# A change to a kernel

A Trainium2 kernel in raw Bass. Each change is traced through the code before it is run; then its result is given, and at the end why.

## The inputs

From the reference program:

~~~python
D_MODEL = 1024
BATCH = 1
SEQ = 256
DEPTH = 2
HEAD_DIM = 64
NSA_HEADS = 8
NSA_KV_HEADS = 2
NSA_GROUP = NSA_HEADS // NSA_KV_HEADS
NSA_WIDTH = NSA_HEADS * HEAD_DIM
KV_WIDTH = NSA_KV_HEADS * HEAD_DIM
CMP_LEN = 32
CMP_STRIDE = 16
CMP_HIDDEN = 2 * HEAD_DIM
SEL_BLOCK = 64
N_SELECT = 16
WINDOW = 512
Q_BLOCK = 128
MASK_VALUE = -1e30
SEL_FORCE = 1e6
CONV_WIDTH = 256
CONV_K = 3
HGRN_HEADS = 4
HGRN_WIDTH = HGRN_HEADS * HEAD_DIM
HGRN_CHUNK = 64
LB_FLOOR = 1e-30
MIX_WIDTH = NSA_WIDTH + CONV_WIDTH + HGRN_WIDTH
ROPE_THETA = 10000.0
MEM_LEN = 256
CROSS_HEADS = 4
CROSS_WIDTH = CROSS_HEADS * HEAD_DIM
N_GROUPS = 4
EXPERTS_PER_GROUP = 8
N_EXPERTS = N_GROUPS * EXPERTS_PER_GROUP
EXPERT_TOP_K = 2
D_EXPERT = 512
RMS_EPS = 1e-6
IN_SIZES = (NSA_WIDTH, KV_WIDTH, KV_WIDTH, KV_WIDTH, KV_WIDTH, KV_WIDTH, KV_WIDTH, NSA_HEADS * 3,
            CONV_WIDTH, CONV_WIDTH, CONV_WIDTH, HGRN_WIDTH, HGRN_WIDTH, HGRN_WIDTH, HGRN_WIDTH)
IN_WIDTH = sum(IN_SIZES)
def setup_inputs(seed: int = 0) -> dict:
    key = jax.random.key(seed)
    ks = jax.random.split(key, 24)
    f32 = jnp.float32
    def nrm(k, shape, scale):
        return jax.random.normal(k, shape, f32) * scale
    def gain(k, shape):
        return 1.0 + 0.1 * jax.random.normal(k, shape, f32)
    D = D_MODEL
    return {
        'x': nrm(ks[0], (BATCH, SEQ, D), 1.0),
        'mem': nrm(ks[1], (BATCH, MEM_LEN, D), 1.0),
        'w_in': nrm(ks[2], (DEPTH, D, IN_WIDTH), D ** -0.5),
        'conv_w': nrm(ks[3], (DEPTH, CONV_K, CONV_WIDTH), CONV_K ** -0.5),
        'cmp_pe': nrm(ks[4], (DEPTH, 2, CMP_LEN, HEAD_DIM), 0.02),
        'cmp_w1': nrm(ks[5], (DEPTH, 2, CMP_LEN * HEAD_DIM, CMP_HIDDEN), (CMP_LEN * HEAD_DIM) ** -0.5),
        'cmp_w2': nrm(ks[6], (DEPTH, 2, CMP_HIDDEN, HEAD_DIM), CMP_HIDDEN ** -0.5),
        'hgrn_lb_logits': nrm(ks[7], (DEPTH, HGRN_WIDTH), 1.0),
        'hgrn_norm': gain(ks[8], (DEPTH, HGRN_WIDTH)),
        'w_out': nrm(ks[9], (DEPTH, MIX_WIDTH, D), MIX_WIDTH ** -0.5),
        'cross_wq': nrm(ks[10], (DEPTH, D, CROSS_WIDTH), D ** -0.5),
        'cross_wkv': nrm(ks[11], (DEPTH, D, 2 * CROSS_WIDTH), D ** -0.5),
        'cross_wo': nrm(ks[12], (DEPTH, CROSS_WIDTH, D), CROSS_WIDTH ** -0.5),
        'router_group_w': nrm(ks[13], (DEPTH, D, N_GROUPS), D ** -0.5),
        'router_group_b': nrm(ks[14], (DEPTH, N_GROUPS), 0.01),
        'router_expert_w': nrm(ks[15], (DEPTH, D, N_EXPERTS), D ** -0.5),
        'router_expert_b': nrm(ks[16], (DEPTH, N_EXPERTS), 0.01),
        'expert_w_gate_up': nrm(ks[17], (DEPTH, N_EXPERTS, D, 2 * D_EXPERT), D ** -0.5),
        'expert_w_down': nrm(ks[18], (DEPTH, N_EXPERTS, D_EXPERT, D), D_EXPERT ** -0.5),
        'norm_mix': gain(ks[19], (DEPTH, D)),
        'norm_cross': gain(ks[20], (DEPTH, D)),
        'norm_mem': gain(ks[21], (DEPTH, D)),
        'norm_ffn': gain(ks[22], (DEPTH, D)),
        'norm_final': gain(ks[23], (D,)),
    }
def setup_inputs(seed=0):
    import zlib
    import numpy as np
    out = dict(_drawn_inputs(seed))
    spreads = {}
    factors = {'cmp_pe': 2.998, 'router_group_b': 4.522}
    for name, (base, spread) in spreads.items():
        noise = np.random.default_rng([zlib.crc32(name.encode()), seed]).standard_normal(out[name].shape)
        drawn = base * np.exp(spread * noise) if base else spread * noise
        out[name] = jnp.asarray(drawn.astype(out[name].dtype))
    for name, factor in factors.items():
        out[name] = (out[name] * factor).astype(out[name].dtype)
    return out
~~~

## The kernel

This version passes the check below. Parts that the changes do not touch are left out, as marked.

~~~python
from contextlib import ExitStack
import concourse.bass as bass
from concourse import mybir
F32 = mybir.dt.float32
BF16 = mybir.dt.bfloat16
U8 = mybir.dt.uint8
I32 = mybir.dt.int32
ALU = mybir.AluOpType
ACT = mybir.ActivationFunctionType
AX = mybir.AxisListType.X
P = 128
D = 1024
EPS = 1e-6
LB_FLOOR = 1e-30
# ... lines 15 to 24 left out
HALVES = [1, 2, 4, 8, 16, 32, 64]
GROUPS = [(br, tt, i, n) for tt, heads in enumerate((((0, 4),), ((0, 2), (2, 2)))) for br in ("sel", "win")
          for i, n in heads]
NN = len(GROUPS)
GROUPS += [("cross", tt, 0, 2) for tt in range(2)]
NG = len(GROUPS)
USES = {
    0: ["xT1", "dg_0", "lv1_0", "lv2_0", "lv4_0", "lv8_0", "cc", "lv16_0", "lv32_0", "ch", "lv64_0", "off_0",
# ... lines 33 to 45 stand in the diff
N_UNITS = 12
# ... lines 47 to 53 stand in the diff
def flat(ap):
    names = "abc"[:len(ap.shape) - 1]
    return ap if len(names) == 1 else ap.rearrange(f"p {' '.join(names)} -> p ({' '.join(names)})")
def hymba(nc, L, x, mem, w_units, w_gu, w_dn, norm_final,
          params, lb_logits, consts, masks, out):
    T = 256
    DEPTH = L
    E = w_gu.shape[1]
    PAIRS = E // 2
    MAXP = T // SLOTS
    NPAR = params.shape[2]
    ctx = ExitStack()
    with ctx:
        def sb(name, shape, dt=F32):
            return ctx.enter_context(nc.sbuf_tensor(name, shape, dt))
        def sem(name):
            return ctx.enter_context(nc.semaphore(name))
        banks = [ctx.enter_context(nc.psum_tensor(f"bank{b}", [P, 512], F32)) for b in range(8)]
        h = sb("h", [P, 2, 1024])
        memT = sb("memT", [P, 8, 256])
        xnT = sb("xnT", [P, 8, 256])
        xhat = sb("xhat", [P, 2, 1024])
        cst = sb("cst", [P, consts.shape[1]])
        cbf = sb("cbf", [P, 544], BF16)
        chosen_b = sb("chosen_b", [P, 2, 32], BF16)
        lvmask = sb("lvmask", [P, 8, 128], U8)
        par = sb("par", [P, DEPTH, NPAR])
        lb_in = sb("lb_in", [P, DEPTH, 2])
        lbf = sb("lbf", [P, DEPTH, 2])
        oml = sb("oml", [P, DEPTH, 2])
        small = sb("small", [P, 254])
# ... lines 85 to 89 left out
        ring = sb("ring", [P, 3, 4096])
        share = sb("share", [P, 12288])
        rest = sb("rest", [P, 4352])
        ident = cst[:, 0:128]
        perm = cst[:, 128:256]
        tri = cst[:, 256:384]
        ones = cst[:, 384:512]
# ... lines 97 to 119 left out
        def two(ap):
            return ap.rearrange("p (c t) -> p c t", c=2)
# ... lines 122 to 125 left out
        f_, q_, k_ = two(f_b), two(q_b), two(k_b)
        qt_b, kt_b = [qt0_b, qt1_b], [kt0_b, kt1_b]
        qt, kt = [two(qt0_b), two(qt1_b)], [two(kt0_b), two(kt1_b)]
        a01 = share[:, 4608:5632].rearrange("p (n h t) -> p n h t", n=4, h=2)
        A_ = [t.rearrange("p (h t) -> p h t", h=4) for t in (a0_b, a1_b, ao_b)]
        hi_ = two(hi_b)
        qraw = qraw_b.rearrange("p (i t) -> p i t", i=GRP)
        qrot = qrot_b.rearrange("p (i t) -> p i t", i=GRP)
        kraw, krot = two(kraw_b), two(krot_b)
        v_of = {"sel": two(vv[:, 0:256]), "win": two(vv[:, 256:512])}
        vblk = vblk_b.rearrange("p (i c) -> p i c", i=GRP)
        mask_in = rest[:, 0:1024].rearrange("p (m t) -> p m t", m=8)
# ... lines 138 to 143 stand in the diff
        mem_raw = two(share[:, 0:2048])
        mem_sq = two(share[:, 2048:4096])
        (cvb_b, cvc_b, cvh_b, cvy_b) = cut(rest[:, 0:2048], [512] * 4)
        cv_b, cv_c, cv_h, cv_y = two(cvb_b), two(cvc_b), two(cvh_b), two(cvy_b)
        cv_u = two(rest[:, 2048:2048 + 516])
        memk, memv, cq = [two(rest[:, 2564 + 512 * n:3076 + 512 * n]) for n in range(3)]
        coT = cv_b
        flatx = xnT[:, :, :].rearrange("p k t -> p (k t)")
        def probs(n):
            if n < NN:
                return probs_b if n % 2 else probs_a
            return flatx[:, 0:1024] if n % 2 else rest[:, 1024:2048]
        def pT_of(n):
            return pT if n < NN else flatx[:, 1024:2048]
# ... lines 158 to 161 left out
        cvw = sb("cvw", [P, 6])
        (ssq, rs, hsum, hrs, lbt, cmx, csum, crr) = cut(small[:, 0:92], [2, 2, 8, 8, 24, 16, 16, 16])
# ... lines 164 to 169 stand in the diff
        xg = xg_b.rearrange("p (k s) -> p k s", k=8)
        pm = pm_b.rearrange("p (t e s) -> p t e s", t=2, e=BLOCKS)
# ... lines 172 to 195 left out
        filled = [sem(f"bank{b}_filled") for b in range(8)]
        drained = [sem(f"bank{b}_drained") for b in range(8)]
        efilled_of = [[sem(f"ebank{b}_filled_{l}") for b in range(8)] for l in range(DEPTH)]
        edrained_of = [[sem(f"ebank{b}_drained_{l}") for b in range(8)] for l in range(DEPTH)]
        dloaded = [sem(f"dense{s}_loaded") for s in range(3)]
        eloaded_of = [[sem(f"expert{s}_loaded_{l}") for s in range(6)] for l in range(DEPTH)]
        odd_loaded_of = [[sem(f"odd_expert{s}_loaded_{l}") for s in range(3)] for l in range(DEPTH)]
        vloaded = sem("memory_value_weights_loaded")
        small_read_of = [sem(f"smaller_first_rows_read_{l}") for l in range(DEPTH)]
        half_read_of = [sem(f"gate_up_first_rows_read_{l}") for l in range(DEPTH)]
        events = {}
        def ev(name):
            of = name[0:2] if name in LEVELS_Q or name in LEVELS_K else name
            if of not in events:
                events[of] = sem(of)
            return events[of]
        def nth(name, l):
            for order in (LEVELS_Q, LEVELS_K):
                if name in order:
# ... lines 215 to 221 stand in the diff
        dve_step, pool_step, setup_step = sem("dve_step"), sem("pool_step"), sem("setup_step")
        stepped_of = [sem(f"ranks_stepped_{l}") for l in range(DEPTH)]
        onehot_of = [sem(f"onehot_ready_{l}") for l in range(DEPTH)]
        pg_of = [sem(f"gated_onehot_ready_{l}") for l in range(DEPTH)]
        class Chain:
            def __init__(self, eng, semaphore, base, steps, apart=False):
                self.apart = apart
                self.eng, self.sem, self.base, self.n, self.steps = eng, semaphore, base, 0, steps
            def link(self, ins):
                self.n += 1
                ins.then_inc(self.sem, 1)
                self.eng.wait_ge(self.sem, self.base + self.n)
                if self.apart:
                    alone(self.eng)
            def close(self):
                assert self.n == self.steps, (str(self.sem), self.n, self.steps)
        def alone(eng):
            eng.nop(nofuse=True)
        def bank_free(eng, l, use):
            b, n = PLACE[use]
            eng.wait_ge(drained[b], l * len(USES[b]) + (n + 1))
            return banks[b]
        def bank_done(ins, use):
            ins.then_inc(filled[PLACE[use][0]], 1)
        def bank_full(eng, l, use):
            b, n = PLACE[use]
            eng.wait_ge(filled[b], l * len(USES[b]) + (n + 1))
            return banks[b]
        def bank_drained(ins, use):
            ins.then_inc(drained[PLACE[use][0]], 1)
        def wait_drained(eng, l, use):
            b, n = PLACE[use]
            eng.wait_ge(drained[b], l * len(USES[b]) + (n + 2))
        def unit_view(s, n, c):
            return dense[:, s, 0:n * c].rearrange("p (k c) -> p k c", k=n)
# ... lines 257 to 269 left out
            return slot_of(s), w_dn[l, e] if part == 2 else w_gu[l, e, part]
        block = ctx.enter_context(nc.Block())
# ... lines 272 to 280 stand in the diff
                efilled, half_read, small_read = efilled_of[l], half_read_of[l], small_read_of[l]
                eloaded, odd_loaded = eloaded_of[l], odd_loaded_of[l]
                def load_unit(u):
                    s = u % 3
                    if u >= 3:
                        bank_full(sp, l, LAST_USE[u - 3])
# ... lines 287 to 354 left out
                it = sp.snap(odd_reg, min_val=1, max_val=MAXP * PAIRS)
                other_rows(PAIRS - 1, True, it)
# ... lines 357 to 363 stand in the diff
            sp.wait_ge(s_out, 16)
        @block.tensor
# ... lines 366 to 379 stand in the diff
                half_read, small_read = half_read_of[l], small_read_of[l]
                onehot_ready, pg_ready = onehot_of[l], pg_of[l]
                def wait(name):
                    pe.wait_ge(ev(name), nth(name, l))
# ... lines 384 to 386 left out
                def project_T(out_ap, lhsT_of, src, rhs_cols=slice(0, 256)):
                    for k in range(8):
                        ins = mm(out_ap, lhsT_of(k), src[:, k, rhs_cols], k == 0, k == 7)
                    return ins
# ... lines 391 to 394 left out
                def two_T(use, unit, c0, src):
                    bk = bank_free(pe, l, use)
                    for c in range(2):
                        ins = project_T(bk[:, c * 256:(c + 1) * 256],
                                        lambda k: unit[:, k, c0 + c * P:c0 + (c + 1) * P], src)
                    bank_done(ins, use)
                def two_N(use, unit, c0, c1, src):
# ... lines 402 to 405 left out
                    bank_done(ins, use)
                def turn(prefix, stage, tt, rows=xhat):
                    wait(f"xhat{tt}_{stage}" if rows is xhat else f"h{tt}_{stage}")
                    for j in range(2):
                        bk = bank_free(pe, l, f"{prefix}T{tt * 2 + j}")
                        for d in range(4):
                            k = 4 * j + d
                            ins = pe.transpose(bk[:, d * P:(d + 1) * P], rows[:, tt, k * P:(k + 1) * P], ident)
                        bank_done(ins, f"{prefix}T{tt * 2 + j}")
                if l:
                    for b in (0, 1):
# ... lines 417 to 436 stand in the diff
                    for n in range(4):
                        cols = slice((n // 2) * P, (n // 2 + 1) * P)
                        for half in range(2):
                            ch = slice(half * HD, (half + 1) * HD)
                            ins = mm(bks[half][:, n * P:(n + 1) * P], kk[ch, n % 2, cols], qq[ch, n % 2, cols],
                                     True, True)
                            if n == 3:
                                bank_done(ins, f"{name}_{half}")
# ... lines 445 to 550 left out
                def values(n):
                    wait_drained(pe, l, f"t{n}_0")
# ... lines 553 to 683 left out
                def cross_query(tt):
# ... lines 685 to 687 left out
                    for c in range(2):
                        ins = project_T(bk[:, c * P:(c + 1) * P], lambda k: wq_v[:, k, c * P:(c + 1) * P], xnT,
                                        slice(tt * P, (tt + 1) * P))
                    bank_done(ins, f"cq{tt}")
                def memory_values(tt):
                    w = wkv_v.rearrange("p (k c) -> p k c", k=8)
                    return project_N(banks[7][:, tt * 256:(tt + 1) * 256], w, 0, 256, memG_ring, tt)
                def cross_out(tt):
                    settled(f"xo{tt}")
                    for n in range(2):
                        use = f"co{2 * tt + n}"
                        bank_free(pe, l, use)
                        out_proj(use, 0, 2, 1, coT, tt, lambda k: wo_v[:, k, n * 512:(n + 1) * 512])
# ... lines 701 to 707 stand in the diff
                cross_query(0)
                bank_done(memory_values(1), "memv")
                settled("cq0")
                scores(NN)
                turn("y", "cross", 1)
                cross_query(1)
                turn_probs(NN)
                settled("cq1", "memv")
                scores(NN + 1)
                bank_free(pe, l, "xo0")
                values(NN)
# ... lines 719 to 761 left out
                def pair(t, odd, slot_of):
# ... lines 763 to 825 left out
                    for tt in range(2):
                        for n in range(2):
                            b = (6 if tt == 0 else 4) + n
                            mm(banks[b][:, 0:512], pgT[:, tt * P:(tt + 1) * P], ys[:, n * 512:(n + 1) * 512],
# ... lines 830 to 833 left out
                n_pairs = npass * PAIRS
        @block.scalar
# ... lines 836 to 849 stand in the diff
                def wait(name):
                    act.wait_ge(ev(name), nth(name, l))
                def drain(use, pairs):
                    bk = bank_full(act, l, use)
                    for out_ap, part, scale in pairs:
                        ins = copy(out_ap, part(bk), scale)
                    return ins
                def squares(stage, tt):
                    return act.activation(xhat[:, tt, :], h[:, tt, :], ACT.Square, accum_out=ssq[:, tt:tt + 1])
                def scale(stage):
                    act.activation(xhat[:, 0, :], h[:, 0, :], ACT.Identity,
                                   scale=rs[:, 0:1]).then_inc(ev("xhat0_" + stage), 1)
# ... lines 862 to 867 left out
                def turned(prefix, gain, tt):
                    bk = bank_full(act, l, f"{prefix}T{2 * tt + 1}")
                    alone(act)
                    for d in range(4):
                        ins = act.activation(xnT[:, 4 + d, tt * P:(tt + 1) * P], bk[:, d * P:(d + 1) * P],
                                             ACT.Identity, scale=pcol(l, gain + 4 + d, 1))
# ... lines 874 to 891 stand in the diff
                bank_drained(drain("ksvs", [(kraw[:, 0, :], lambda b: b[:, 0:256], 1.0),
                                            (vv[:, 0:256], lambda b: b[:, 256:512], 1.0)]), "ksvs")
                bank_drained(drain("q0", [(qraw_b[:, 0:512], whole, 1.0)]), "q0")
                bank_drained(drain("q1", [(qraw_b[:, 512:1024], whole, 1.0)]), "q1")
                bk = bank_full(act, l, "cmph")
                act.activation(cmp_e, bk[:, 0:P], ACT.Exp, scale=-1.0).then_inc(ev("cmp_e"), 1)
                bk = bank_full(act, l, "hidT")
                copy(flat(cmp_hk[:, :, :]), bk[:, 0:64])
                hid_v = bk[:, 64:128].rearrange("p (v c) -> p v c", v=KV)[:, :, 0:NCMP]
                for i in range(GRP):
                    ins = copy(cmp_hv[:, i, :].rearrange("p (v c) -> p v c", v=KV), hid_v)
                bank_drained(ins, "hidT")
                bank_drained(drain("kw", [(kraw[:, 1, :], lambda b: b[:, 0:256], 1.0)]), "kw")
# ... lines 905 to 907 left out
                bank_drained(act.activation(gate[:, :, :], b3[:, :, P:152], ACT.Exp, scale=-1.0), "vwgl")
                def exps(n):
# ... lines 910 to 912 left out
                    for v in range(2):
                        bk = banks[PLACE[f"s{n}_{v}"][0]]
                        for j in range(nh):
                            at = v * 512 + j * nk
                            s = v * nh + j
                            ins = act.activation(probs(n)[:, at:at + nk], bk[:, j * nk:(j + 1) * nk], ACT.Exp,
                                                 bias=att_nb[n % 2][:, s:s + 1], scale=HD ** -0.5,
                                                 accum_out=att_sum[n % 2][:, s:s + 1])
                        bank_drained(ins, f"s{n}_{v}")
                def keep_pT(n):
                    bank_drained(drain(f"t{n}_0", [(pT_of(n)[:, 0:512], whole, 1.0)]), f"t{n}_0")
# ... lines 924 to 927 left out
                bank_drained(drain("cb", [(cvb_b, whole, 1.0)]), "cb")
                bank_drained(drain("cmp_t", [(cmpPT, lambda b: b[:, 0:256], 1.0)]), "cmp_t")
                exps(1)
                keep_pT(0)
                bank_drained(drain("cc", [(cvc_b, whole, 1.0)]), "cc")
# ... lines 933 to 936 left out
                bank_drained(copy(hgr_b, whole(bk)), "hg")
                wait("o_tile0")
                copy(mixT[:, 0:2, 0:P], two(banks[6][:, 0:512])[:, :, 0:P]).then_inc(ev("mix0_heads01"), 1)
                exps(3)
                keep_pT(2)
                bank_drained(drain("ch", [(cvh_b, whole, 1.0)]), "ch")
                exps(4)
                keep_pT(3)
                for half in range(2):
                    use = f"off_{half}"
                    ao = A_[2].rearrange("p (c h) t -> p c h t", h=2)[:, :, half, :]
                    bank_drained(drain(use, [(ao, lambda b: two(b[:, 0:256]), 1.0)]), use)
                bank_drained(drain("hi", [(hi_b, whole, 1.0)]), "hi")
# ... lines 950 to 952 left out
                act.activation(kt0_b, whole(bk), ACT.Square).then_inc(ev("o_squares"), 1)
                keep_pT(5)
                bank_drained(drain("o6", [(mixT[:, 0:2, P:256], lambda b: two(b[:, 0:512])[:, :, P:256], 1.0)]), "o6")
                bk = bank_full(act, l, "hot")
# ... lines 957 to 959 left out
                bank_drained(ins, "hot")
                def keep_queries(tt):
                    bank_drained(drain(f"cq{tt}", [(cq[:, :, tt * P:(tt + 1) * P], lambda b: two(b[:, 0:256]), 1.0)]),
                                 f"cq{tt}")
                norm("cross", 0)
# ... lines 965 to 971 stand in the diff
                keep_pT(NN)
                exps(NN + 1)
                keep_pT(NN + 1)
                bank_drained(drain("xo1", [(coT[:, :, P:256], lambda b: two(b[:, 0:256]), 1.0)]), "xo1")
# ... lines 976 to 979 left out
                for tt in range(2):
                    wait(f"rstd{tt}_ffn")
                    act.activation(xhat[:, tt, :], h[:, tt, :], ACT.Identity,
                                   scale=rs[:, tt:tt + 1]).then_inc(ev(f"xhat{tt}_ffn"), 1)
                wait("route_in")
                act.activation(rexp[:, :, 0:5], rlog[:, :, 0:5], ACT.Exp).then_inc(ev("route_exp"), 1)
# ... lines 986 to 988 left out
                with act.Fori(0, npass * PAIRS) as t:
                    it = t
                    act.wait_ge(efilled[2], it + 1)
                    act.activation(sgate[UP, 0:512], banks[2][0:HD, 0:512], ACT.Silu).then_inc(edrained[2], 1)
                    act.wait_ge(efilled[3], it + 1)
                    act.activation(sgate[UP, 512:768], banks[3][0:HD, 0:256], ACT.Silu).then_inc(edrained[3], 1)
                    act.wait_ge(efilled[6], it * 2 + 1)
                    act.activation(ht_b, banks[6][:, 0:384], ACT.Copy).then_inc(edrained[6], 1)
                    act.wait_ge(efilled[4], it * 2 + 1)
                    act.activation(ys[0:HD, 0:512], banks[4][0:HD, 0:512], ACT.Copy).then_inc(edrained[4], 1)
                    act.wait_ge(efilled[5], it * 2 + 1)
                    for q in (0, 2):
                        ins = act.activation(ys[2 * SLOTS:3 * SLOTS, q * 256:(q + 1) * 256],
                                             banks[5][q * SLOTS:(q + 1) * SLOTS, 0:256], ACT.Copy)
                    ins.then_inc(edrained[5], 1)
                n_pairs = npass * PAIRS
            act.wait_ge(ev("h_mix"), DEPTH + 1)
            for tt in range(2):
                ins = act.activation(xhat[:, tt, :], h[:, tt, :], ACT.Square, accum_out=ssq[:, tt:tt + 1])
            ins.then_inc(ev("squares_final"), 1)
            act.wait_ge(ev("rstd_final"), 1)
            act.activation(xhat[:, 0, :], h[:, 0, :], ACT.Identity, scale=rs[:, 0:1]).then_inc(ev("xhat0_final"), 1)
        @block.gpsimd
        def _(pool):
# ... lines 1013 to 1023 stand in the diff
            for l in range(DEPTH):
                chain = Chain(pool, pool_step, l * POOL_STEPS, POOL_STEPS, apart=True)
                def wait(name):
                    pool.wait_ge(ev(name), nth(name, l))
                    alone(pool)
# ... lines 1029 to 1032 left out
                chain.link(pool.memset(cv_u[:, :, 0:2], 0.0))
                chain.link(pool.memset(g_b, 1.0))
                chain.link(pool.memset(a0_b, 0.0))
# ... lines 1036 to 1043 stand in the diff
                    return halves(g_b, L)[:, :, 0, :]
                wait("f_ready")
                tot_at = {}
# ... lines 1047 to 1055 left out
                for L in HALVES[1:] + [128]:
# ... lines 1057 to 1067 left out
                    if L == 4:
                        wait_drained(pool, l, "q0")
                        wait_drained(pool, l, "q1")
                        tt_(qrot, qraw, cos.unsqueeze(1).broadcast_to([P, GRP, 256]), ALU.mult).then_inc(ev("q_cos"), 1)
                    if L == 8:
                        wait_drained(pool, l, "ksvs")
                        wait_drained(pool, l, "kw")
                        tt_(krot, kraw, cos.unsqueeze(1).broadcast_to([P, 2, 256]), ALU.mult).then_inc(ev("k_cos"), 1)
# ... lines 1076 to 1089 left out
                tt_(flat(mixT[:, 4:6, :]), cvy_b, cvb_b, ALU.mult).then_inc(ev("conv_done"), 1)
                chain.close()
                if l + 1 < DEPTH:
                    pool.wait_ge(pg_of[l], 2)
                    alone(pool)
                    gained(xnT[:, :, :], l + 1).then_inc(ev("memG"), 1)
        @block.vector
        def _(dve):
            V = dve
            MUL, ADD, SUB, MAX, MIN, EQ, GT, LT = (ALU.mult, ALU.add, ALU.subtract, ALU.max, ALU.min, ALU.is_equal,
                                                   ALU.is_gt, ALU.is_lt)
            setup = Chain(dve, setup_step, 0, None)
            def bc(ap, *shape):
                return ap.broadcast_to([P, *shape])
            def inverse_root(link, y, squares, scale):
                n = y.shape[1]
                x, t = root_x[:, 0:n], root_t[:, 0:n]
                link(V.tensor_scalar(x, squares, scale, EPS, MUL, ADD))
                link(V.tensor_scalar(t.bitcast(I32), x.bitcast(I32), 1, None, ALU.logical_shift_right))
                link(V.tensor_scalar(y.bitcast(I32), t.bitcast(I32), -1.0, float(0x5F3759DF), MUL, ADD))
                for step in range(3):
                    link(V.tensor_tensor(t, y, y, MUL))
                    link(V.scalar_tensor_tensor(t, t, -0.5, x, MUL, MUL))
                    ins = V.scalar_tensor_tensor(y, t, 1.5, y, ADD, MUL)
# ... lines 1114 to 1154 stand in the diff
                chain = Chain(dve, dve_step, l * DVE_STEPS, DVE_STEPS)
                link = chain.link
                def wait(name):
                    dve.wait_ge(ev(name), nth(name, l))
# ... lines 1159 to 1161 left out
                def norm(stage, tt):
                    wait(f"squares{tt}_{stage}")
                    own(f"rstd{tt}_{stage}", inverse_root(link, rs[:, tt:tt + 1], ssq[:, tt:tt + 1], 1.0 / D))
# ... lines 1165 to 1167 left out
                def turned(prefix, gain, tt):
                    bk = bank_full(dve, l, f"{prefix}T{2 * tt}")
                    g = bc(pcol(l, gain, 4).unsqueeze(2), 4, P)
                    bank_drained(V.tensor_tensor(xnT[:, 0:4, tt * P:(tt + 1) * P],
                                                 bk[:, 0:512].rearrange("p (d t) -> p d t", d=4), g, MUL),
                                 f"{prefix}T{2 * tt}")
                def add_out(prefix, stage, tt):
                    for n in range(2):
                        use = f"{prefix}{tt * 2 + n}"
                        bk = bank_full(dve, l, use)
                        hh = h[:, tt, n * 512:(n + 1) * 512]
                        bank_drained(V.tensor_tensor(hh, hh, bk[:, 0:512], ADD), use)
# ... lines 1180 to 1182 left out
                def done(name, col):
                    V.memset(scratch[:, col:col + 1], 0.0).then_inc(ev(name), 1)
                done("h_mix", 25)
                wait("squares_mix")
                own("rstd_mix", inverse_root(link, rs, ssq, 1.0 / D))
# ... lines 1188 to 1193 stand in the diff
                link(V.scalar_tensor_tensor(k_b, f_b, 1e37, tmp, MIN, MUL))
                for c in range(2):
                    ins = V.tensor_scalar(f_[:, c, :], two(tmp)[:, c, :], oml[:, l, c:c + 1], lbf[:, l, c:c + 1],
                                          MUL, ADD)
                own("f_ready", ins)
# ... lines 1199 to 1204 stand in the diff
                    if L == 1:
                        wait("tot2")
                    if L < 128:
                        ff = f_b.rearrange("p (n s u) -> p n s u", s=2, u=L)
                        link(V.tensor_tensor(ff[:, :, 1, :], ff[:, :, 1, :],
                                             bc(ff[:, :, 0, L - 1:L], 256 // L, L), MUL))
                def level_mask(name, m):
                    for half in range(2):
                        use = f"{name}_{half}"
                        bk = bank_full(dve, l, use)
# ... lines 1215 to 1217 left out
                        bank_drained(V.copy_predicated(a01[:, :, half, :], bc(lvmask[:, m, :].unsqueeze(1), 4, P),
                                                       bk[:, 0:512].rearrange("p (n t) -> p n t", n=4)), use)
                prev_level = {"lv1": "dg"} | {f"lv{2 * L}": f"lv{L}" for L in HALVES[:-1]}
                def rotate(use, rot, name, last):
                    bk = bank_full(dve, l, use)
                    s = bc(sin.unsqueeze(1), 2, 256)
                    bank_drained(V.tensor_tensor(two(tmp), two(bk[:, 0:512]), s, MUL), use)
# ... lines 1225 to 1240 left out
                def normalise(n):
# ... lines 1242 to 1251 left out
                    V.tensor_tensor(pp, pp, bc(r.unsqueeze(2), 2 * nh, 512 // nh), MUL).then_inc(ev("p_scaled"), 1)
                def keep_pT(n):
                    bk = bank_full(dve, l, f"t{n}_1")
                    bank_drained(V.tensor_copy(pT_of(n)[:, 512:1024], bk[:, 0:512]), f"t{n}_1")
# ... lines 1256 to 1267 left out
                bank_drained(ins, "ckv")
# ... lines 1269 to 1275 left out
                bank_drained(V.memset(scratch[:, 26:27], 0.0), "cmph")
# ... lines 1277 to 1282 left out
                wait_drained(dve, l, "vwgl")
# ... lines 1284 to 1288 left out
                bank_drained(V.tensor_tensor(
# ... lines 1290 to 1297 left out
                for v in range(KV):
# ... lines 1299 to 1301 left out
                    bank_drained(V.tensor_tensor(cp4[:, :, v, :], sc,
# ... lines 1303 to 1321 left out
                V.tensor_tensor(cp, cp, bc(crr.unsqueeze(2), 16, NCMP), MUL).then_inc(ev("cmp_p"), 1)
# ... lines 1323 to 1334 left out
                V.tensor_copy(mixT[:, 2:4, 0:P], two(banks[7][:, 0:512])[:, :, 0:P]).then_inc(ev("mix0_heads23"), 1)
# ... lines 1336 to 1356 left out
                bank_drained(V.tensor_tensor(o_, bk[:, 0:512].rearrange("p (g e) -> p g e", e=HD),
                                             bc(hrs.unsqueeze(2), 8, HD), MUL), "av")
                wait_drained(dve, l, "av")
# ... lines 1360 to 1362 left out
                bank_drained(V.tensor_copy(mixT[:, 2:4, P:256], two(bk[:, 0:512])[:, :, P:256]), "o7")
# ... lines 1364 to 1374 left out
                bank_drained(V.tensor_copy(coT[:, :, 0:P], two(bk[:, 0:256])), "xo0")
# ... lines 1376 to 1389 left out
                bank_drained(ins, "rt")
# ... lines 1391 to 1406 left out
                V.tensor_tensor(chosen_b[:, :, :], r_o1, r_o2, ADD).then_inc(ev("chosen"), 1)
                V.tensor_tensor(rlog[:, :, 0:4], lg, bc(r_mg.unsqueeze(2), 2, 4), SUB)
                V.tensor_tensor(rlog[:, :, 4], r_e2, r_e1, SUB).then_inc(ev("route_in"), 1)
# ... lines 1410 to 1435 left out
                bank_drained(V.tensor_copy(r_cnt, bk[:, 2 * E:3 * E]), "pos")
# ... lines 1437 to 1473 left out
                with dve.Fori(0, npass * PAIRS) as t:
# ... lines 1475 to 1489 left out
                    V.tensor_copy(pgT, banks[7][0:ROWS, 0:256]).then_inc(edrained[7], 1)
                    dve.wait_ge(efilled[4], it * 2 + 1)
                    V.tensor_copy(ys[0:HD, 512:1024], banks[4][UP, 0:512]).then_inc(edrained[4], 1)
# ... lines 1493 to 1497 left out
                    for tt in range(2):
                        for n in range(2):
# ... lines 1500 to 1502 left out
                            V.tensor_tensor(hh, hh, banks[b][:, 0:512], ADD).then_inc(edrained[b], 1)
# ... lines 1504 to 1507 left out
            V.memset(scratch[:, 31:32], 0.0).then_inc(ev("h_mix"), 1)
            dve.wait_ge(s_gain, 16)
            dve.wait_ge(ev("squares_final"), 1)
            inverse_root(setup.link, rs, ssq, 1.0 / D).then_inc(ev("rstd_final"), 1)
# ... lines 1512 to 1516 left out
            V.memset(scratch[:, 32:33], 0.0).then_inc(ev("out_ready"), 1)
def constants():
# ... lines 1519 to 1542 left out
    masks = [s == t] + [(s // (2 * L) == t // (2 * L)) & (s % (2 * L) < L) & (t % (2 * L) >= L) for L in HALVES]
    return f, np.concatenate([np.stack(masks, 1).reshape(P, -1), bf], axis=1).astype(np.float32)
def kernel(**inputs):
# ... lines 1546 to 1550 left out
    L = a["w_in"].shape[0]
# ... lines 1552 to 1559 left out
    params = _np.concatenate([
# ... lines 1561 to 1584 left out
    f, masks = constants()
# ... lines 1586 to 1600 left out
~~~

## The check

Each version is built for the chip and then run in the instruction-level simulator with its race detector on. The run must end, and the outputs must be finite and agree with the reference within bounds. A version can fail by a data race, a semaphore race, a deadlock, NaN or inf, wrong values, a read of memory that it has not written, or a refusal by the build. The simulator fills memory that was never written with NaN and refuses most reads of bytes that still belong to an earlier tile.

## Change 1, to the kernel above

~~~diff
--- before.py
+++ after.py
@@ -33,13 +33,13 @@
         "wo0", "wo2", "yT0", "cq0", "yT2", "co0", "co2", "zT2"],
     1: ["xT2", "dg_1", "lv1_1", "lv2_1", "lv4_1", "cb", "lv8_1", "lv16_1", "hg", "lv32_1", "lv64_1", "off_1", "hi",
         "wo1", "wo3", "yT1", "yT3", "cq1", "co1", "co3", "zT3", "pos"],
-    2: ["memk", "xT3", "cmph", "vwgl", "cmp_s_0"] + [f"s{n}_0" for n in range(NN)] + ["av"]
+    2: ["xT3", "rsrow", "cmph", "vwgl", "cmp_s_0"] + [f"s{n}_0" for n in range(NN)] + ["av"]
        + [f"s{n}_0" for n in range(NN, NG)],
     3: ["xT0", "hf", "ksvs", "cmpo", "cmp_s_1"] + [f"s{n}_1" for n in range(NG)],
     4: ["hq", "hidT", "rk", "cmp_t"] + [f"t{n}_0" for n in range(NG)] + ["zT0"],
     5: ["ckv", "rq0"] + [f"t{n}_1" for n in range(NN)] + ["hot"] + [f"t{n}_1" for n in range(NN, NG)] + ["zT1"],
     6: ["q0", "rq1", "o6", "xo0", "rt"],
-    7: ["q1", "kw", "o7", "memv", "xo1"],
+    7: ["memk", "q1", "kw", "o7", "memv", "xo1"],
 }
 PLACE = {name: (b, n) for b, names in USES.items() for n, name in enumerate(names)}
 DVE_STEPS, POOL_STEPS = 162, 23
@@ -47,7 +47,8 @@
 W2_AT = 8 * (C_CB - C_KW)
 UNIT_COLS = [2048, 4096, 4096, 4096, 4096, W2_AT + 128, 4096, 4096, 2048, 4096, 4096, 4096]
 LAST_USE = ["memk", "hq", "ksvs", "q1", "cmph", "cmpo", "cc", "hi", "hg", "wo2", "wo3", "co3"]
-N_SETUP = 4
+N_SETUP = 2
+MEM_BANKS = [0, 4, 5, 6]
 LEVELS_Q = [f"qt{n}" for n in HALVES + [128]]
 LEVELS_K = [f"kt{n}" for n in HALVES[1:] + [128]]
 STEPS_AHEAD = 4
@@ -138,6 +139,7 @@
         (memG_b, wkv_v, probs_a, probs_b, pT, cmpPT, cmpP, xe_b, cmp_x, cmp_e, mixT_b) = cut(
             ring[:, :, :].rearrange("p s c -> p (s c)"),
             [2048, 2048, 1024, 1024, 1024, 256, 256, 1040, 128, 128, 2048])
+        mem_diag = ring[:, :, :].rearrange("p s c -> p (s c)")[:, 11024:11280]
         mixT = mixT_b.rearrange("p (k t) -> p k t", k=8)
         memG_ring = memG_b.rearrange("p (k t) -> p k t", k=8)
         xe = xe_b[:, 0:1024].rearrange("p (g a c) -> p g a c", g=4, a=16)
@@ -164,6 +166,7 @@
         att_mx, att_nb, att_sum, att_rr = [
             [small[:, 190 + 16 * n + 8 * b:198 + 16 * n + 8 * b] for b in range(2)] for n in range(4)]
         scratch = small[:, 136:172]
+        mem_rs, mem_ssq = small[:, 92:94], small[:, 94:96]
         root_x, root_t = small[:, 172:180], small[:, 180:188]
         (xg_b, ys_b, sgate, hid, ht_b, pm_b, pg_b, pgt_b) = cut(
             rest[:, :], [8 * ROWS, 1024, 768, 768, 384, 2 * ROWS, 2 * ROWS, 256])
@@ -215,7 +218,11 @@
                     return l * len(order) + order.index(name) + 1
             return l + 1
         s_consts = sem("constants_loaded")
-        s_setup = sem("inputs_loaded")
+        s_setup = sem("masks_and_bounds_loaded")
+        s_par = sem("params_loaded")
+        s_x = sem("x_loaded")
+        s_ident = sem("identity_loaded")
+        mem_gained = sem("mem_gained")
         s_mem = sem("mem_loaded")
         s_gain = sem("final_gain_loaded")
         s_out = sem("out_stored")
@@ -272,9 +279,10 @@
         @block.sync
         def _(sp):
             sp.dma_start(mem_raw, mem.rearrange("(t p) d -> p t d", p=P)).then_inc(s_mem, 16)
-            sp.dma_start(cst[:, :], consts).then_inc(s_consts, 16)
-            sp.dma_start(par[:, :, :], params.rearrange("l p n -> p l n")).then_inc(s_setup, 16)
-            sp.dma_start(h[:, :, :], x.rearrange("(t p) d -> p t d", p=P)).then_inc(s_setup, 16)
+            sp.dma_start(cst[:, 0:128], consts[:, 0:128]).then_inc(s_ident, 16)
+            sp.dma_start(par[:, :, :], params.rearrange("l p n -> p l n")).then_inc(s_par, 16)
+            sp.dma_start(h[:, :, :], x.rearrange("(t p) d -> p t d", p=P)).then_inc(s_x, 16)
+            sp.dma_start(cst[:, 128:], consts[:, 128:]).then_inc(s_consts, 16)
             sp.dma_start(rest[:, 0:1568], masks).then_inc(s_setup, 16)
             sp.dma_start(lb_in[:, :, :], lb_logits).then_inc(s_setup, 16)
             for l in range(DEPTH):
@@ -357,7 +365,7 @@
                 down(PAIRS - 1, True, it)
                 sp.wait_ge(efilled[3], it + 1)
                 alone(sp)
-            sp.wait_ge(ev("memG_ring"), DEPTH)
+            sp.wait_ge(ev("memG_ring"), DEPTH - 1)
             sp.dma_start(gain_row, norm_final.partition_broadcast(P)).then_inc(s_gain, 16)
             sp.wait_ge(ev("out_ready"), 1)
             sp.dma_start(out.rearrange("(t p) d -> p t d", p=P), xhat[:, :, :]).then_inc(s_out, 16)
@@ -366,14 +374,14 @@
         def _(pe):
             def mm(out_ap, lhsT, rhs, start, stop):
                 return pe.matmul(out_ap, lhsT=lhsT, rhs=rhs, start=start, stop=stop, skip_group_check=True)
-            pe.wait_ge(s_consts, 16)
-            pe.wait_ge(ev("mem_hat"), 2)
+            pe.wait_ge(s_ident, 16)
+            pe.wait_ge(s_mem, 16)
             for j in range(4):
                 for d in range(2):
                     for tt in range(2):
-                        ins = pe.transpose(banks[j][:, (d * 2 + tt) * P:(d * 2 + tt + 1) * P],
+                        ins = pe.transpose(banks[MEM_BANKS[j]][:, (d * 2 + tt) * P:(d * 2 + tt + 1) * P],
                                            mem_raw[:, tt, (2 * j + d) * P:(2 * j + d + 1) * P], ident)
-            ins.then_inc(ev("mem_turned"), 1)
+                ins.then_inc(ev("mem_turned"), 1)
             n_pairs = None
             for l in range(DEPTH):
                 efilled, edrained = efilled_of[l], edrained_of[l]
@@ -417,20 +425,36 @@
                         pe.wait_ge(edrained_of[l - 1][b], n_pairs + 2)
                     for b in (2, 3):
                         pe.wait_ge(edrained_of[l - 1][b], n_pairs * 2 + 1)
-                wait("memG")
+                    pe.wait_ge(edrained_of[l - 1][7], n_pairs * 2 + 1)
+                    pe.wait_ge(ev("memG"), l)
+                else:
+                    pe.wait_ge(mem_gained, 4)
                 unit_loaded(pe, l, 0)
-                two_T("memk", unit_view(0, 8, 256), 0, xnT)
-                turn("x", "mix", 0)
-                turn("x", "mix", 1)
+                bk = bank_free(pe, l, "memk")
+                for c in range(2):
+                    u = unit_view(0, 8, 256)
+                    ins = project_T(bk[:, c * 256:(c + 1) * 256], lambda k: u[:, k, c * P:(c + 1) * P],
+                                    xnT if l else memG_ring)
+                    if c == 1:
+                        bank_done(ins, "memk")
+                    if c == l:
+                        turn("x", "mix", 0)
+                        turn("x", "mix", 1)
                 if l:
                     for b in (4, 5):
                         pe.wait_ge(edrained_of[l - 1][b], n_pairs * 3 + 1)
-                    for b in (6, 7):
-                        pe.wait_ge(edrained_of[l - 1][b], n_pairs * 2 + 1)
+                    pe.wait_ge(edrained_of[l - 1][6], n_pairs * 2 + 1)
                 settled("xT0", "xT1", "xT2", "xT3")
                 unit_loaded(pe, l, 1)
                 u = unit_view(1, 8, 512)
                 two_T("hf", u, C_HF - C_HQ, xnT)
+                wait("mem_diag")
+                if l == 0:
+                    pe.wait_ge(s_consts, 16)
+                bk = bank_free(pe, l, "rsrow")
+                for tt in range(2):
+                    ins = mm(bk[:, tt * P:(tt + 1) * P], ones, mem_diag[:, tt * P:(tt + 1) * P], True, True)
+                bank_done(ins, "rsrow")
                 two_T("hq", u, 0, xnT)
                 def level(name, kk, qq):
                     bks = [bank_free(pe, l, f"{name}_{half}") for half in range(2)]
@@ -701,7 +725,8 @@
                 wo_v = dense[:, 2, 2048:4096].rearrange("p (k c) -> p k c", k=2)
                 turn("y", "cross", 0)
                 pe.wait_ge(vloaded, l * 16 + 16)
-                wait("memG_ring")
+                if l:
+                    pe.wait_ge(ev("memG_ring"), l)
                 bank_free(pe, l, "memv")
                 memory_values(0)
                 unit_loaded(pe, l, 11)
@@ -836,14 +861,11 @@
         def _(act):
             def copy(out_ap, in_ap, scale=1.0):
                 return act.activation(out_ap, in_ap, ACT.Copy, scale=scale)
-            act.wait_ge(s_mem, 16)
-            for tt in range(2):
-                ins = act.activation(mem_sq[:, tt, :], mem_raw[:, tt, :], ACT.Square, accum_out=ssq[:, tt:tt + 1])
-            ins.then_inc(ev("mem_squares"), 1)
-            act.wait_ge(s_consts, 16)
-            act.wait_ge(s_setup, 16 * N_SETUP)
-            act.wait_ge(ev("lb_in"), 1)
-            act.activation(flat(oml[:, :, :]), flat(lbf[:, :, :]), ACT.Exp).then_inc(ev("lb_exp"), 1)
+            def keep_mem(j):
+                act.wait_ge(mem_gained, j + 1)
+                copy(flat(memT[:, 2 * j:2 * j + 2, :]),
+                     banks[MEM_BANKS[j]][:, 0:512]).then_inc(drained[MEM_BANKS[j]], 1)
+            keep_mem(0)
             n_pairs = None
             for l in range(DEPTH):
                 efilled, edrained = efilled_of[l], edrained_of[l]
@@ -874,18 +896,31 @@
                     bank_drained(ins, f"{prefix}T{2 * tt + 1}")
                 def whole(bk):
                     return bk[:, 0:512]
+                if l == 0:
+                    act.wait_ge(s_ident, 16)
                 act.activation(scratch[:, 33:34], ident[:, 0:1], ACT.Exp)
                 if l:
                     for b in (6, 7):
                         act.wait_ge(edrained_of[l - 1][b], n_pairs * 2 + 1)
+                if l == 0:
+                    act.wait_ge(s_x, 16)
                 squares("mix", 0)
                 wait("h_mix")
                 squares("mix", 1).then_inc(ev("squares_mix"), 1)
-                bank_drained(drain("memk", [(flat(memk), whole, 1.0)]), "memk")
                 wait("rstd_mix")
                 scale("mix")
                 turned("x", G_MIX, 0)
                 turned("x", G_MIX, 1)
+                if l == 0:
+                    for j in range(1, 4):
+                        keep_mem(j)
+                    act.wait_ge(s_mem, 16)
+                    for tt in range(2):
+                        ins = act.activation(mem_sq[:, tt, :], mem_raw[:, tt, :], ACT.Square,
+                                             accum_out=mem_ssq[:, tt:tt + 1])
+                    ins.then_inc(ev("mem_squares"), 1)
+                    act.wait_ge(ev("lb_in"), 1)
+                    act.activation(flat(oml[:, :, :]), flat(lbf[:, :, :]), ACT.Exp).then_inc(ev("lb_exp"), 1)
                 bk = bank_full(act, l, "hf")
                 bank_drained(act.activation(f_b, whole(bk), ACT.Exp, scale=-1.0), "hf")
                 bank_drained(drain("hq", [(q_b, whole, HD ** -0.5)]), "hq")
@@ -965,7 +1000,10 @@
                 norm("cross", 1)
                 turned("y", G_CROSS, 0)
                 keep_queries(0)
-                bank_drained(drain("memv", [(flat(memv), whole, 1.0)]), "memv")
+                bk = bank_full(act, l, "memv")
+                for tt in range(2):
+                    ins = copy(memv[:, tt, :], bk[:, tt * 256:(tt + 1) * 256], mem_rs[:, tt:tt + 1])
+                bank_drained(ins, "memv")
                 turned("y", G_CROSS, 1)
                 exps(NN)
                 keep_queries(1)
@@ -1013,11 +1051,9 @@
             for b in range(8):
                 for l in range(DEPTH):
                     pool.memset(scratch[:, b + 12 * l:b + 12 * l + 1], 0.0).then_inc(edrained_of[l][b], 1)
-            for b in range(4, 8):
-                pool.memset(scratch[:, 4 + b:5 + b], 0.0).then_inc(drained[b], 1)
-            pool.wait_ge(s_consts, 16)
-            pool.wait_ge(s_setup, 16 * N_SETUP)
-            pool.wait_ge(ev("memT_ready"), 1)
+            for n, b in enumerate((1, 2, 3, 7)):
+                pool.memset(scratch[:, 8 + n:9 + n], 0.0).then_inc(drained[b], 1)
+            pool.wait_ge(ev("setup_done"), 1)
             def gained(place, l):
                 gain = pcol(l, G_MEM, 8).unsqueeze(2).broadcast_to([P, 8, 256])
                 return pool.tensor_tensor(place, memT[:, :, :], gain, ALU.mult)
@@ -1036,8 +1072,9 @@
                 chain.link(pool.memset(xe[:, :, :, NCMP - 1], 0.0))
                 chain.link(pool.memset(xe_b[:, 1024:1040], 0.0))
                 pool.memset(a1_b, 0.0).then_inc(ev("a_zero"), 1)
-                wait("xhat1_mix")
-                gained(memG_ring, l).then_inc(ev("memG_ring"), 1)
+                if l:
+                    wait("xhat1_mix")
+                    gained(memG_ring, l).then_inc(ev("memG_ring"), 1)
                 def halves(ap, L):
                     return ap.rearrange("p (n s u) -> p n s u", s=2, u=L)
                 def lower(L):
@@ -1114,41 +1151,36 @@
                     if step < 2:
                         link(ins)
                 return ins
-            dve.wait_ge(s_mem, 16)
-            dve.wait_ge(ev("mem_squares"), 1)
-            setup.link(inverse_root(setup.link, rs, ssq, 1.0 / D))
-            for tt in range(2):
-                V.tensor_scalar(mem_raw[:, tt, :], mem_raw[:, tt, :], rs[:, tt:tt + 1], None,
-                                MUL).then_inc(ev("mem_hat"), 1)
-            dve.wait_ge(s_consts, 16)
-            dve.wait_ge(s_setup, 16 * N_SETUP)
-            V.tensor_copy(lvmask[:, :, :], mask_in).then_inc(ev("masks"), 1)
-            V.tensor_copy(cbf[:, :], rest[:, 1024:1568]).then_inc(ev("masks"), 1)
-            mx, tot_, run = lbt[:, 0:2], lbt[:, 2:4], lbt[:, 4:6]
-            setup.link(V.tensor_reduce(mx, lb_in[:, :, :].rearrange("p l c -> p c l"), AX, MAX))
-            V.tensor_tensor(lbf[:, :, :], lb_in[:, :, :], bc(mx.unsqueeze(1), DEPTH, 2), SUB).then_inc(ev("lb_in"), 1)
-            dve.wait_ge(ev("lb_exp"), 1)
-            setup.link(V.tensor_reduce(tot_, oml[:, :, :].rearrange("p l c -> p c l"), AX, ADD))
-            setup.link(V.reciprocal(tot_, tot_))
-            setup.link(V.tensor_tensor(oml[:, :, :], oml[:, :, :], bc(tot_.unsqueeze(1), DEPTH, 2), MUL))
-            setup.link(V.tensor_copy(lbf[:, 0, :], oml[:, 0, :]))
-            for j in range(1, DEPTH):
-                setup.link(V.tensor_tensor(lbf[:, j, :], lbf[:, j - 1, :], oml[:, j, :], ADD))
-            setup.link(V.tensor_copy(run, oml[:, 0, :]))
-            setup.link(V.tensor_tensor(lbf[:, :, :], lbf[:, :, :], bc(run.unsqueeze(1), DEPTH, 2), SUB))
-            setup.link(V.tensor_scalar(oml[:, :, :], lbf[:, :, :], -1.0, 1.0, MUL, ADD))
-            setup.link(V.tensor_scalar(lbf[:, :, :], lbf[:, :, :], LB_FLOOR, None, MAX))
-            dve.wait_ge(ev("mem_turned"), 1)
+            dve.wait_ge(s_par, 16)
             for j in range(4):
+                dve.wait_ge(ev("mem_turned"), j + 1)
                 g = bc(pcol(0, G_MEM + 2 * j, 2).unsqueeze(2), 2, 256)
-                ins = V.tensor_tensor(xnT[:, 2 * j:2 * j + 2, :], two(banks[j][:, 0:512]), g, MUL)
-            ins.then_inc(ev("memG"), 1)
-            for j in range(4):
-                V.tensor_copy(flat(memT[:, 2 * j:2 * j + 2, :]), banks[j][:, 0:512]).then_inc(drained[j], 1)
-            for j in range(4):
-                dve.wait_ge(drained[j], 1)
-            dve.wait_ge(ev("masks"), 2)
-            V.memset(scratch[:, 24:25], 0.0).then_inc(ev("memT_ready"), 1)
+                V.tensor_tensor(memG_ring[:, 2 * j:2 * j + 2, :], two(banks[MEM_BANKS[j]][:, 0:512]), g,
+                                MUL).then_inc(mem_gained, 1)
+            def set_up():
+                dve.wait_ge(ev("mem_squares"), 1)
+                setup.link(inverse_root(setup.link, mem_rs, mem_ssq, 1.0 / D))
+                dve.wait_ge(s_consts, 16)
+                dve.wait_ge(s_ident, 16)
+                dve.wait_ge(s_setup, 16 * N_SETUP)
+                V.tensor_copy(lvmask[:, :, :], mask_in).then_inc(ev("masks"), 1)
+                V.tensor_copy(cbf[:, :], rest[:, 1024:1568]).then_inc(ev("masks"), 1)
+                mx, tot_, run = lbt[:, 0:2], lbt[:, 2:4], lbt[:, 4:6]
+                setup.link(V.tensor_reduce(mx, lb_in[:, :, :].rearrange("p l c -> p c l"), AX, MAX))
+                V.tensor_tensor(lbf[:, :, :], lb_in[:, :, :], bc(mx.unsqueeze(1), DEPTH, 2), SUB).then_inc(ev("lb_in"), 1)
+                dve.wait_ge(ev("lb_exp"), 1)
+                setup.link(V.tensor_reduce(tot_, oml[:, :, :].rearrange("p l c -> p c l"), AX, ADD))
+                setup.link(V.reciprocal(tot_, tot_))
+                setup.link(V.tensor_tensor(oml[:, :, :], oml[:, :, :], bc(tot_.unsqueeze(1), DEPTH, 2), MUL))
+                setup.link(V.tensor_copy(lbf[:, 0, :], oml[:, 0, :]))
+                for j in range(1, DEPTH):
+                    setup.link(V.tensor_tensor(lbf[:, j, :], lbf[:, j - 1, :], oml[:, j, :], ADD))
+                setup.link(V.tensor_copy(run, oml[:, 0, :]))
+                setup.link(V.tensor_tensor(lbf[:, :, :], lbf[:, :, :], bc(run.unsqueeze(1), DEPTH, 2), SUB))
+                setup.link(V.tensor_scalar(oml[:, :, :], lbf[:, :, :], -1.0, 1.0, MUL, ADD))
+                setup.link(V.tensor_scalar(lbf[:, :, :], lbf[:, :, :], LB_FLOOR, None, MAX))
+                dve.wait_ge(ev("masks"), 2)
+                V.memset(scratch[:, 24:25], 0.0).then_inc(ev("setup_done"), 1)
             for l in range(DEPTH):
                 efilled, edrained = efilled_of[l], edrained_of[l]
                 onehot_ready, pg_ready, stepped = onehot_of[l], pg_of[l], stepped_of[l]
@@ -1188,6 +1220,11 @@
                 V.tensor_scalar(xhat[:, 1, :], h[:, 1, :], rs[:, 1:2], None, MUL).then_inc(ev("xhat1_mix"), 1)
                 turned("x", G_MIX, 0)
                 turned("x", G_MIX, 1)
+                if l == 0:
+                    set_up()
+                for tt in range(2):
+                    ins = V.tensor_scalar(mem_diag[:, tt * P:(tt + 1) * P], ident, mem_rs[:, tt:tt + 1], None, MUL)
+                ins.then_inc(ev("mem_diag"), 1)
                 wait_drained(dve, l, "hf")
                 link(V.tensor_scalar(tmp, f_b, 1e37, 1.0, MIN, ADD))
                 link(V.reciprocal(tmp, tmp))
@@ -1199,6 +1236,11 @@
                 for c in range(2):
                     ins = V.tensor_scalar(k_[:, c, :], k_[:, c, :], oml[:, l, c:c + 1], None, MUL)
                 ins.then_inc(ev("k_ready"), 1)
+                bk = bank_full(dve, l, "rsrow")
+                bank_drained(V.tensor_copy(mem_diag, bk[:, 0:256]), "rsrow")
+                wait_drained(dve, l, "rsrow")
+                bk = bank_full(dve, l, "memk")
+                bank_drained(V.tensor_tensor(memk, two(bk[:, 0:512]), bc(mem_diag.unsqueeze(1), 2, 256), MUL), "memk")
                 def level_q(L):
                     i = (HALVES + [128]).index(L)
                     own(f"qt{L}", V.tensor_tensor(qt_b[i % 2], q_b, f_b, MUL))
~~~

### Trace

1. Hunks, in order.
- USES: "memk" moves from bank 2 to the head of bank 7, and "rsrow" becomes bank 2's second use.
- Constants: `N_SETUP = 2`, `MEM_BANKS = [0, 4, 5, 6]`.
- `mem_diag`: ring columns 11024 to 11280. `mem_rs`, `mem_ssq`: small columns 92 to 96.
- Semaphores `s_par`, `s_x`, `s_ident`, `mem_gained`.
- SP: the constants load is split; loads are reordered; the `memG_ring` wait falls to `DEPTH - 1`.
- PE: raw `mem` is transposed into MEM_BANKS; memk is interleaved with the x turns; an rsrow matmul is added; the memG waits change.
- ACT: `keep_mem`; squares of mem after the x turns; the memk drain goes; memv is scaled by `mem_rs`.
- Pool: initial credits for banks 1, 2, 3, 7; waits on `setup_done`; layer 0's `memG_ring` write goes.
- DVE: `memG_ring` from PSUM; `set_up()` inside layer 0; `mem_diag`, the rsrow copy, the memk multiply.

2. Ring space. The cut sums to 2048+2048+3072+512+1040+256 = 8976, then mixT to 11024. `mem_diag` ends at 11280, below 12288, and overlaps no name in that cut. It lies in ring slot 2, which expert weights also use. In layer 1 DVE writes it after `turned("x", ...)`, which needs PE transposes of layer 1, issued after all of layer 0's expert matmuls; those had waited for their loads. The expert load guards of layer 0 are in omitted lines, but the DVE read ends before q1 (step 4), so before mixT, in the same slot, is finished with.

3. Bank credits. Initial increments: ACT's `keep_mem(0..3)` on banks 0, 4, 5, 6, and Pool's on `(1, 2, 3, 7)`. Each bank gets exactly one, and uses wait for `l * len + n + 1`. Bank 2 keeps its length, since memk left and rsrow came. Bank 7 has six uses: layer 0's memk waits for 1, layer 1's for 7 = 1 + 6. The balance holds if every use drains once: memk by DVE, rsrow by DVE, the others as before.

4. Do bank 2 and bank 7 hand over in time? xT3 fills bank 2 and ACT drains it (count 2); rsrow's `bank_free` wants 2. DVE copies rsrow out (count 3), and `wait_drained` wants n + 2 = 3, its own completed copy. cmph then wants 3. For bank 7, q1 wants 2, which is memk's drain by DVE. Both rsrow matmuls have start set and write disjoint columns; by the Trainium skill's PSUM page, a start clears bits and not data, so the second leaves the first's values alone.

5. Does layer 0 start without a circle? PE needs only `s_ident` and `s_mem`, then increments `mem_turned` once per bank j. DVE waits `s_par` and j + 1, multiplies into `memG_ring`, and increments `mem_gained` to 4. ACT's `keep_mem(0)` needs 1 and frees bank 0 for xT1. PE runs memk c = 0, then `turn` waits for the xhat events. These need ACT's squares (after `s_x`), DVE's rstd and ACT's scale, none of which needs memk. PE then finishes c = 1 and signals memk. Nothing closes a circle here.

6. `set_up()` in the middle of the layer. DVE first finishes its x turns, then waits `mem_squares`. ACT reaches those squares after its own turns and `keep_mem(1..3)`, which need `mem_gained` at 2 to 4, already given. DVE gives `lb_in`, ACT gives `lb_exp`, DVE ends `set_up` and makes `mem_diag`. PE may fill hf meanwhile and waits at `wait("mem_diag")`; ACT drains hf after `lb_exp`. No wait points backwards. `set_up` uses `setup.link`, so the layer chain gains no link and `DVE_STEPS` 162 stands.

7. mem_raw and mem_sq alias share columns 0 to 4096, where f, q, k and others may live. Can something overwrite them early? Pool's memsets wait for `setup_done`, after DVE saw `mem_turned` 4 and `mem_squares`. ACT's `f_b` follows `wait_ge(ev("lb_in"), 1)`, whose producer had waited `mem_squares`. DVE's own writes follow `set_up`. The masks in rest are copied before `lb_in` and `setup_done`, and ACT's `cb`, `cc` and `ch` drains and Pool's `cv_h` and `cv_y` writes over them follow those. All closed.

8. Readers of split loads. ACT's `pcol` reads in `turned` follow `rstd_mix`, produced after DVE's `s_par`. DVE's read of h follows `squares_mix`, produced after `s_x`. `ident` is covered by `s_ident` on PE, ACT and DVE; `ones` by PE's `s_consts` before rsrow. cbf is complete before `mem_diag` reaches PE. Pool receives everything through `setup_done`, including `memT`, since `keep_mem` precedes the squares on ACT, whose queue is strict FIFO.

9. memG counts. Pool increments "memG" once, at the end of layer 0; layer 1 waits for `l` = 1. `memG_ring` is incremented once, in layer 1; PE waits for 1 and SP waits for `DEPTH - 1` = 1, the same production point as before. Layer 0's memory values follow `mem_gained` 4. In layer 1 the x turns come after both memk halves (`c == l`), so xnT is not overwritten under memk; in layer 0 memk reads `memG_ring`, so turning after c = 0 is harmless. PE's bank 7 wait on `edrained_of` was moved before layer 1's memk.

10. Values. The old code scaled each token row by rs before the transpose. Now K's projection is multiplied by rs along its token columns: ones transposed times diag(rs) gives rs on every partition, 128 tokens per tt. V has tokens on partitions, scaled by `mem_rs[:, tt:tt + 1]`. memT is stored unscaled and layer 1 applies the same factors, so the algebra agrees. The memk multiply has one PSUM and one SBUF input, `[P, 2, 256]` each, within the one-PSUM-input rule.

11. Legality of memv: `copy(..., mem_rs[...])` passes a per-partition scale with `ACT.Copy`, where printed code uses Identity for pointer scales. The Trainium skill's ScalarE page gives scale as an immediate or a `[128,1]` operand; its tables page names special operand handling for Copy without detail. No printed line refuses it, though some risk stays.

12. Lifetime of small 92 to 96: printed names take 0 to 92, 136 to 188 and 190 to 254. Whether an omitted name takes 92 to 136 cannot be seen. The values must survive into layer 1's memv, so an overlap would give wrong values. The new semaphores are few.

13. memk's wait before cross scores: once ACT drained it from bank 2, now DVE drains bank 7 and PE passes that drain at q1, long before `scores(NN)`. DVE's write into rest in layer 1 follows PE's layer 1 memk and ACT's layer 1 hf drain, hence all expert reads and writes there.

14. No fault was met. The riskiest new access is DVE's overwrite of `mem_diag` with the rsrow result, closed by `bank_full(dve, l, "rsrow")` before it and `wait_drained(dve, l, "rsrow")` after it. What remains is the unseen use of small 92 to 96 and Copy with a pointer scale. The forecast is a pass.

Verdict before the run: it passes the check (chance of passing: 82 in 100).

### Result

The version passed the check. It also gave the right result on a Trainium2 chip.

## Why change 1 passed

A near version failed with a semaphore race:

~~~text
SemaphoreRace: PE (I-1682) waits for semaphore $174 constants_loaded >= 16, which can be met by SP (I-53) (incremented it to 16) and also by SP (I-57) (incremented it to 32): on hardware the wait may pass after either.
~~~

From that version to this one:

~~~diff
--- before.py
+++ after.py
@@ -222,4 +222,5 @@
         s_par = sem("params_loaded")
         s_x = sem("x_loaded")
+        s_ident = sem("identity_loaded")
         mem_gained = sem("mem_gained")
         s_mem = sem("mem_loaded")
@@ -279,8 +280,7 @@
         def _(sp):
             sp.dma_start(mem_raw, mem.rearrange("(t p) d -> p t d", p=P)).then_inc(s_mem, 16)
-            sp.dma_start(cst[:, 0:128], consts[:, 0:128]).then_inc(s_consts, 16)
+            sp.dma_start(cst[:, 0:128], consts[:, 0:128]).then_inc(s_ident, 16)
             sp.dma_start(par[:, :, :], params.rearrange("l p n -> p l n")).then_inc(s_par, 16)
-            for tt in range(2):
-                sp.dma_start(h[:, tt, :], x[tt * P:(tt + 1) * P, :]).then_inc(s_x, 16)
+            sp.dma_start(h[:, :, :], x.rearrange("(t p) d -> p t d", p=P)).then_inc(s_x, 16)
             sp.dma_start(cst[:, 128:], consts[:, 128:]).then_inc(s_consts, 16)
             sp.dma_start(rest[:, 0:1568], masks).then_inc(s_setup, 16)
@@ -375,5 +375,5 @@
             def mm(out_ap, lhsT, rhs, start, stop):
                 return pe.matmul(out_ap, lhsT=lhsT, rhs=rhs, start=start, stop=stop, skip_group_check=True)
-            pe.wait_ge(s_consts, 16)
+            pe.wait_ge(s_ident, 16)
             pe.wait_ge(s_mem, 16)
             for j in range(4):
@@ -451,5 +451,5 @@
                 wait("mem_diag")
                 if l == 0:
-                    pe.wait_ge(s_consts, 32)
+                    pe.wait_ge(s_consts, 16)
                 bk = bank_free(pe, l, "rsrow")
                 for tt in range(2):
@@ -898,5 +898,5 @@
                     return bk[:, 0:512]
                 if l == 0:
-                    act.wait_ge(s_consts, 16)
+                    act.wait_ge(s_ident, 16)
                 act.activation(scratch[:, 33:34], ident[:, 0:1], ACT.Exp)
                 if l:
@@ -906,6 +906,4 @@
                     act.wait_ge(s_x, 16)
                 squares("mix", 0)
-                if l == 0:
-                    act.wait_ge(s_x, 32)
                 wait("h_mix")
                 squares("mix", 1).then_inc(ev("squares_mix"), 1)
@@ -1163,5 +1161,6 @@
                 dve.wait_ge(ev("mem_squares"), 1)
                 setup.link(inverse_root(setup.link, mem_rs, mem_ssq, 1.0 / D))
-                dve.wait_ge(s_consts, 32)
+                dve.wait_ge(s_consts, 16)
+                dve.wait_ge(s_ident, 16)
                 dve.wait_ge(s_setup, 16 * N_SETUP)
                 V.tensor_copy(lvmask[:, :, :], mask_in).then_inc(ev("masks"), 1)
~~~

The easiest place to break was the split constants load. It is now two DMAs, `cst[:, 0:128]` and `cst[:, 128:]`, and PE waits for each of them at a different point. Each has its own semaphore: `s_ident` for the identity, `s_consts` for the rest. PE's transposes wait `pe.wait_ge(s_ident, 16)`, and the `ones` matmul waits `pe.wait_ge(s_consts, 16)`; each count has one producer.

The near version put both loads on `s_consts` and waited 16, then 32. Its message names PE I-1682 waiting for `constants_loaded >= 16`, which SP I-53 (to 16) or I-57 (to 32) may meet. I-1682 is the wait before the first transposes, PE's only printed wait for 16 on that semaphore in the near version. The rule comes from the message and from the Trainium skill's DMA page: each DMA adds up to sixteen single increments as its engines finish, so increments of the later load can complete the count of 16 while part of `ident` has not landed. Waiting for the full 32 is sound, as `16 * N_SETUP` = 32 for two loads on `s_setup` shows.

The near version's two `h` loads on `s_x`, with a wait for 16, have the same shape; likely a second race, not run. The passing version loads `h` once.

The trace in hindsight. The forecast was right. Step 8 decided it: it names `s_ident` for the identity and `s_consts` for `ones`, but only as coverage and without saying that each has one producer, the point on which the near version failed. The counts hold: `mem_diag` ends at 11280, bank 7 starts layer 1 at 7, bank 2 hands over at 2 and 3. Step 12 rested on unseen uses of small columns 92 to 136, and step 11 left `ACT.Copy` with a pointer scale open; the build, the check and the chip run settle both for this kernel. Step 2 rested partly on omitted expert load guards.

To carry over. When one DMA is split so that a consumer can start on the first part, check that the early wait's semaphore has no increment from a second load in flight; on a shared one, a wait for less than the full total is safe only if every increment it does not count is ordered after the wait or after the increments it counts.
